# A change to a kernel

A Trainium2 kernel in Tile. Each change is traced through the code before it is run; then its result is given, and at the end why.

## The inputs

From the reference program:

~~~python
D_MODEL = 1024
BATCH = 1
SEQ = 256
DEPTH = 1
DEC_BATCH = 1
DEC_SEQ = 256
PAST_LEN = 128
GRID_W = 64
NA_HEADS = 16
NA_HEAD_DIM = 64
NA_WIDTH = NA_HEADS * NA_HEAD_DIM
WIN_R = 8
WIN_C = 16
QCB = WIN_C
KCB = 2 * WIN_C
NCB = GRID_W // QCB
SSD_EXPAND = 2
D_INNER = SSD_EXPAND * D_MODEL
SSD_HEAD_DIM = 64
SSD_HEADS = D_INNER // SSD_HEAD_DIM
SSD_GROUPS = 8
SSD_STATE = 128
SSD_CONV = 5
SSD_CHUNK = 128
CONV_CH = D_INNER + 2 * SSD_GROUPS * SSD_STATE
MEM_TOKENS = 256
MEM_HEADS = 4
MEM_HEAD_DIM = 256
MEM_WIDTH = MEM_HEADS * MEM_HEAD_DIM
N_BRANCH = 3
D_FF = 2816
IN_SIZES = (NA_WIDTH, NA_WIDTH, NA_WIDTH, MEM_WIDTH, D_INNER, CONV_CH, 2 * SSD_HEADS, N_BRANCH * D_MODEL)
IN_WIDTH = 3 * NA_WIDTH + MEM_WIDTH + D_INNER + CONV_CH + 2 * SSD_HEADS + N_BRANCH * D_MODEL
RMS_EPS = 1e-6
NEG_INF = -1e30
kernel_name = 'hybrid_na_ssd_memory_encoder'
_first_inputs = setup_inputs
_narrow_inputs = setup_inputs
~~~

The reference program's inputs, by name, type and shape:

~~~text
x_prompt: float32 [1, 256, 1024]
x_sample: float32 [1, 256, 1024]
mem_prompt: float32 [1, 256, 1024]
mem_sample: float32 [1, 256, 1024]
ffn1_norm: float32 [1, 1024]
ffn1_w_gate: float32 [1, 1024, 2816]
ffn1_w_up: float32 [1, 1024, 2816]
ffn1_w_down: float32 [1, 2816, 1024]
mix_norm: float32 [1, 1024]
w_in: float32 [1, 1024, 13376]
na_q_norm: float32 [1, 64]
na_k_norm: float32 [1, 64]
na_rpb: float32 [1, 16, 15, 31]
conv_w: float32 [1, 5, 4096]
conv_b: float32 [1, 4096]
dt_bias_f: float32 [1, 32]
dt_bias_b: float32 [1, 32]
a_log_f: float32 [1, 32]
a_log_b: float32 [1, 32]
ssd_d: float32 [1, 32]
ssd_norm: float32 [1, 2048]
mem_norm: float32 [1, 1024]
w_mem_kv: float32 [1, 1024, 2048]
mem_q_norm: float32 [1, 256]
mem_k_norm: float32 [1, 256]
w_br_na: float32 [1, 1024, 1024]
w_br_ssd: float32 [1, 2048, 1024]
w_br_mem: float32 [1, 1024, 1024]
w_out: float32 [1, 1024, 1024]
ffn2_norm: float32 [1, 1024]
ffn2_w_gate: float32 [1, 1024, 2816]
ffn2_w_up: float32 [1, 1024, 2816]
ffn2_w_down: float32 [1, 2816, 1024]
~~~

## The kernel

This version passes the check below.

~~~python
from collections import deque
import numpy as np
import concourse.bass as bass
from concourse import mybir
F32 = mybir.dt.float32
F32R = mybir.dt.float32r
I32 = mybir.dt.int32
AF = mybir.ActivationFunctionType
ALU = mybir.AluOpType
AX = mybir.AxisListType
PSUM = bass.MemoryType.PSUM
D = 1024
NT = 512
KD = 8
DFF = 2816
HALF = 11
EPS = 1e-6
MAGIC = float(0x5F3759DF)
NEG = -1e30
KEY0 = (0, 8, 24, 32)
STRIP0 = (16, 8, 8, 0)
COL_V, COL_QM, COL_Z, COL_X, COL_B, COL_C, COL_DT, COL_G = (
    2048, 3072, 4096, 6144, 8192, 9216, 10240, 10304)
def make_plan():
    s = []
    def a(kind, key, mat, col, ks=((0, 8),), m=128):
        s.append((kind, key, [(mat, k0, nk, col, m) for k0, nk in ks]))
    def quad(kind, q, mat, col):
        for c in range(4):
            s.append((kind, (q, c), [(mat, 2 * c, 2, col, 512)]))
    def ffn(f):
        for hf in range(2):
            for j in range(HALF * hf, HALF * hf + HALF):
                a("g", (f, j), f + "_w_gate", j * 128)
                a("u", (f, j), f + "_w_up", j * 128)
            k0 = HALF * hf
            for m in range(8):
                a("d", (f, hf, m), f + "_w_down", m * 128, ks=((k0, 6), (k0 + 6, 5)))
    def gate(br, j):
        a("gate", (br, j), "w_in", COL_G + 1024 * ("na", "ssd", "mem").index(br) + 128 * j)
    def branch(br, j):
        a("br", (br, j), "w_br_" + br, 128 * j, ks=((0, 8), (8, 8)) if br == "ssd" else ((0, 8),))
    ffn("ffn1")
    quad("km", 0, "w_mem_kv", 0)
    quad("km", 1, "w_mem_kv", 512)
    quad("vm", 0, "w_mem_kv", 1024)
    quad("vm", 1, "w_mem_kv", 1536)
    a("dt", 0, "w_in", COL_DT, m=64)
    quad("qm", 0, "w_in", COL_QM)
    quad("qm", 1, "w_in", COL_QM + 512)
    quad("v", 0, "w_in", COL_V)
    quad("v", 1, "w_in", COL_V + 512)
    for hf in range(2):
        quad("q", hf, "w_in", 512 * hf)
        quad("k", hf, "w_in", 1024 + 512 * hf)
    for j in range(8):
        gate("mem", j)
        branch("mem", j)
    light = [(f, j) for j in range(8) for f in (gate, branch)]
    for g in range(8):
        for i, (ct, col) in enumerate(((16 + g, COL_B + 128 * g), (24 + g, COL_C + 128 * g), (2 * g, COL_X + 256 * g),
                                       (2 * g + 1, COL_X + 256 * g + 128))):
            a("conv", (g, ct), "w_in", col)
            if i in (0, 2) and light:
                f, j = light.pop(0)
                f("na", j)
        a("z", (g, 0), "w_in", COL_Z + 256 * g)
        a("z", (g, 1), "w_in", COL_Z + 256 * g + 128)
    for j in range(8):
        gate("ssd", j)
    for j in range(8):
        branch("ssd", j)
    for m in range(8):
        a("wo", m, "w_out", m * 128)
    ffn("ffn2")
    return s
PLAN = make_plan()
CHUNKS = [c for _, _, cs in PLAN for c in cs]
OFFS = np.concatenate([[0], np.cumsum([128 * nk * m for _, _, nk, _, m in CHUNKS])])
WTOTAL = int(OFFS[-1])
PCOLS = {}
_n = 0
for _name, _w in (("ffn1", 8), ("mix", 8), ("mem", 8), ("ffn2", 8), ("cw", 160), ("cb", 32), ("qn", 1), ("kn", 1),
                  ("mqn", 2), ("mkn", 2), ("sn", 16), ("dd", 16), ("dtb", 1), ("al", 1)):
    PCOLS[_name] = _n
    _n += _w
NPAR = _n
NCONST = 128 * 9
KEEP, EARLY = 6, 4
TEMPS = set("rw e f e2 ca cb xt yq dg sq jk jn pm pmT nt npT bi st qbd kT nv mq ut".split())
class Layer:
    def __init__(self, tc, ctx, aps):
        self.tc, self.nc, self.a = tc, tc.nc, aps
        nc = self.nc
        self.T, self.V, self.S, self.G = nc.tensor, nc.vector, nc.scalar, nc.gpsimd
        pool = lambda name, bufs, **kw: ctx.enter_context(tc.tile_pool(name=name, bufs=bufs, **kw))
        self.pc = pool("pc", 1)
        self.pg = pool("pg", 58)
        self.pt = pool("pt", 21)
        self.pw = pool("pw", 3)
        self.ps_ = pool("psm", 12)
        self.pm = pool("pm", 5, space=PSUM)
        self.pd = pool("pd", 3, space=PSUM)
        self.dr = pool("dr", 1, space=bass.MemoryType.DRAM)
        self.uid = 0
        self.pending = []
        self.hold = False
        self.queue, self.active, self.done = deque(), [], set()
        self.width = 3
        self.chain = deque()
        self.n_slot = 0
        self.raw, self.split = {}, {}
        self.n_dma = self.n_split = 0
    def name(self, p):
        self.uid += 1
        return f"{p}{self.uid}"
    def g(self, dt=F32, p="g", shape=(128, 512)):
        pl = self.pt if p in TEMPS else self.pg
        return pl.tile(list(shape), dt, tag="g", name=self.name(p))
    def small(self, n, p="s"):
        return self.ps_.tile([128, n], F32, tag="s%d" % (8 if n <= 8 else 32), name=self.name(p))
    def bank(self, p="m"):
        pl = self.pm if p in "mq" else self.pd
        return pl.tile([128, 512], F32, tag="m", name=self.name(p))
    def par(self, name, i=0, rows=slice(0, 128)):
        c = PCOLS[name] + i
        return self.params[rows, c:c + 1]
    def link(self, n=1):
        while n and self.chain:
            self.chain.popleft()()
            n -= 1
    def tt(self, out, a, b, op):
        self.V.tensor_tensor(out=out, in0=a, in1=b, op=op)
        self.link()
    def ts(self, out, a, s1, op0, s2=None, op1=None):
        if op1 is None:
            self.V.tensor_scalar(out=out, in0=a, scalar1=s1, scalar2=None, op0=op0)
        else:
            self.V.tensor_scalar(out=out, in0=a, scalar1=s1, scalar2=s2, op0=op0, op1=op1)
        self.link()
    def stt(self, out, a, s, b, op0, op1):
        self.V.scalar_tensor_tensor(out=out, in0=a, scalar=s, in1=b, op0=op0, op1=op1)
        self.link()
    def act(self, out, x, f, **kw):
        self.S.activation(out=out, in_=x, func=f, **kw)
    def sub_hi(self, lo, x, hi):
        self.tt(lo, x, hi.bitcast(F32), ALU.subtract)
    def split_tile(self, x, p):
        hi, lo = self.g(F32R, p + "h"), self.g(F32R, p + "l")
        self.S.copy(hi, x)
        self.sub_hi(lo, x, hi)
        return hi, lo
    def split_gain(self, x, gain, p):
        hi, lo = self.g(F32R, p + "h"), self.g(F32R, p + "l")
        self.act(hi, x, AF.Copy, scale=gain)
        self.stt(lo, x, gain, hi.bitcast(F32), ALU.mult, ALU.subtract)
        return hi, lo
    def rsqrt(self, src, n, inv):
        v, y, t = self.small(n, "v"), self.small(n, "y"), self.small(n, "t")
        V, add = self.V, self.chain.append
        add(lambda: V.tensor_scalar(out=v, in0=src, scalar1=inv, scalar2=EPS, op0=ALU.mult, op1=ALU.add))
        add(lambda: V.tensor_scalar(out=y.bitcast(I32), in0=v.bitcast(I32), scalar1=-0.5, scalar2=MAGIC,
                                    op0=ALU.mult, op1=ALU.add))
        for _ in range(3):
            add(lambda: V.tensor_tensor(out=t, in0=y, in1=y, op=ALU.mult))
            add(lambda: V.scalar_tensor_tensor(out=t, in0=t, scalar=-0.5, in1=v, op0=ALU.mult, op1=ALU.mult))
            add(lambda: V.scalar_tensor_tensor(out=y, in0=t, scalar=1.5, in1=y, op0=ALU.add, op1=ALU.mult))
        return y
    def fetch(self, upto):
        while self.n_dma <= min(upto, len(CHUNKS) - 1):
            i = self.n_dma
            _, _, nk, _, m = CHUNKS[i]
            t = self.pw.tile([128, 1024], F32, tag="raw", name=self.name("wr"))
            src = self.a["w"][int(OFFS[i]):int(OFFS[i + 1])].rearrange("(p n) -> p n", p=128)
            self.nc.sync.dma_start(out=t[:, :nk * m], in_=src)
            self.raw[i] = t
            self.n_dma += 1
    def ahead(self, ci):
        for i in range(self.n_split, min(ci + 3, len(CHUNKS))):
            self.fetch(i + 2)
            _, _, nk, _, m = CHUNKS[i]
            n = nk * m
            t = self.raw.pop(i)
            hi = self.pw.tile([128, 1024], F32R, tag="hi", name=self.name("wh"))
            lo = self.pw.tile([128, 1024], F32R, tag="lo", name=self.name("wl"))
            self.S.copy(hi[:, :n], t[:, :n])
            self.tt(lo[:, :n], t[:, :n], hi[:, :n].bitcast(F32), ALU.subtract)
            v = lambda z: z[:, :n].rearrange("p (k m) -> p k m", k=nk)
            self.split[i] = (v(hi), v(lo))
            self.n_split = i + 1
    def later(self, key, gen, need=()):
        self.queue.append((key, gen, need, self.n_slot))
    def step(self):
        for item in list(self.active) + [None] * self.width:
            if item is None:
                if len(self.active) >= self.width or not self.queue:
                    return
                _, _, need, born = self.queue[0]
                if born == self.n_slot or not all(k in self.done for k in need):
                    return
                item = self.queue.popleft()
                self.active.append(item)
            try:
                next(item[1])
            except StopIteration:
                self.done.add(item[0])
                self.active.remove(item)
    def require(self, *keys):
        while not all(k in self.done for k in keys):
            if self.pending:
                self.evacuate()
            self.n_slot += 1
            self.step()
    def evacuate(self):
        p, self.pending = self.pending, []
        for f in p:
            f()
    def run(self):
        self.setup()
        ci = 0
        for kind, key, chunks in PLAN:
            pre = getattr(self, "pre_" + kind, None)
            if pre:
                pre(key)
            evac = getattr(self, "do_" + kind)(key, list(range(ci, ci + len(chunks))))
            ci += len(chunks)
            if not self.hold:
                self.evacuate()
            if evac:
                self.pending.append(evac)
            self.step()
            if kind == "gate" and key[0] == "ssd":
                self.step()
            self.n_slot += 1
        self.evacuate()
    def setup(self):
        nc = self.nc
        self.consts = self.pc.tile([128, NCONST], F32, name="consts")
        self.params = self.pc.tile([128, NPAR], F32, name="params")
        dma = nc.sync.dma_start
        self.x = [self.g(p="x") for _ in range(KD)]
        dma(out=self.params, in_=self.a["params"])
        self.fetch(0)
        for k in range(KD):
            dma(out=self.x[k], in_=self.a["xT"][:, k, :])
            if k == 3:
                self.fetch(1)
        self.fetch(2)
        dma(out=self.consts, in_=self.a["consts"])
        c = lambda i, n=1: self.consts[:, 128 * i:128 * (i + n)]
        self.ident, self.ones, self.gele, self.lege = c(0), c(1), c(3, 2), c(6, 2)
        self.tri = (c(2, 2), c(4, 2))
        self.namask = c(8).rearrange("p (n k) -> p n k", n=4)
        self.lots = self.pc.tile([128, 4, 64], F32, name="lots")
        self.half = self.pc.tile([128, 32], F32, name="half")
        self.merged = [None] * 8
        self.oraw = {}
        self.o = {}
        self.scr_x = self.dr.tile([KD, 128, NT], F32, name="scr_x")
        self.scr_v = self.dr.tile([NT, D], F32, name="scr_v")
        self.scr_r = self.dr.tile([2, 32, 2, 256], F32, name="scr_r")
        self.scr_o = self.dr.tile([16, 128, NT], F32, name="scr_o")
        self.ahead(-2)
        self.xs_start("ffn1")
        for k in range(KD):
            self.x_gain(k)
        self.ahead(-1)
        for k in range(KD):
            self.x_square(k)
        c0 = PCOLS["sn"]
        self.ts(self.half, self.params[:, c0:c0 + 32], 0.5, ALU.mult)
    def xs_start(self, which):
        self.xg, self.acc, self.gname = [], None, which
    def sq_tile(self, x):
        q = self.g(p="sq")
        self.act(q, x, AF.Square)
        if self.acc is None:
            self.acc = q
        else:
            self.tt(self.acc, self.acc, q, ALU.add)
    def x_gain(self, k):
        self.xg.append(self.split_gain(self.x[k], self.par(self.gname, k), "xg"))
    def x_square(self, k):
        self.sq_tile(self.x[k])
        if k == KD - 1:
            self.hold = True
            self.later(("R", self.gname), self.t_R(self.acc), ())
    def rows_to_cols(self, *accs):
        ps = self.bank("sum")
        for t in range(4):
            for i, acc in enumerate(accs):
                self.T.matmul(ps[:, t:t + 1], acc[:, t * 128:(t + 1) * 128], self.ones[:, 0:1],
                              start=i == 0, stop=i == len(accs) - 1)
        return ps
    def spread(self, col):
        dg = self.g(p="dg")
        for t in range(4):
            self.chain.append(lambda t=t: self.V.tensor_scalar(
                out=dg[:, t * 128:(t + 1) * 128], in0=self.ident, scalar1=col[:, t:t + 1], scalar2=None, op0=ALU.mult))
        return dg
    def spread_mm(self, dg):
        self.link(99)
        ps = self.bank("R")
        for t in range(4):
            s = slice(t * 128, (t + 1) * 128)
            self.T.matmul(ps[:, s], self.ones, dg[:, s], start=True, stop=True)
        return ps
    def t_R(self, acc):
        ps = self.rows_to_cols(acc)
        dg = self.spread(self.rsqrt(ps[:, 0:4], 4, 1.0 / D))
        yield
        ps = self.spread_mm(dg)
        self.R = self.g(p="R")
        self.V.tensor_copy(self.R, ps)
        self.hold = False
    def unit(self, cis, xs, m=128):
        ps = self.bank()
        n = sum(CHUNKS[c][2] for c in cis)
        i = 0
        for c in cis:
            self.ahead(c)
            wh, wl = self.split.pop(c)
            for kk in range(CHUNKS[c][2]):
                xh, xl = xs[i]
                self.T.matmul(ps[:m], wh[:, kk, :], xh, start=i == 0, stop=False)
                self.T.matmul(ps[:m], wh[:, kk, :], xl, start=False, stop=False)
                self.T.matmul(ps[:m], wl[:, kk, :], xh, start=False, stop=i == n - 1)
                i += 1
        return ps
    def quad(self, key, cis, xs):
        _, c = key
        if c == 0:
            self.qb = [self.bank("q") for _ in range(4)]
        ci, = cis
        self.ahead(ci)
        wh, wl = self.split.pop(ci)
        order = [(kk, t) for kk in range(2) for t in range(4)] if c < 3 else [(kk, t) for t in range(4) for kk in range(2)]
        for kk, t in order:
            k = 2 * c + kk
            xh, xl = (z[:, t * 128:(t + 1) * 128] for z in xs[k])
            self.T.matmul(self.qb[t], xh, wh[:, kk, :], start=k == 0, stop=False)
            self.T.matmul(self.qb[t], xl, wh[:, kk, :], start=False, stop=False)
            self.T.matmul(self.qb[t], xh, wl[:, kk, :], start=False, stop=k == KD - 1)
        return self.qb if c == 3 else None
    def do_g(self, key, cis):
        f, j = key
        if j % HALF == 0:
            self.h = []
        ps = self.unit(cis, self.xg)
        def evac():
            t = self.g(p="gp")
            self.tt(t, ps, self.R, ALU.mult)
            s = self.g(p="sl")
            self.act(s, t, AF.Silu)
            self.tt(s, s, self.R, ALU.mult)
            self.sR = s
        return evac
    def do_u(self, key, cis):
        f, j = key
        ps = self.unit(cis, self.xg)
        def evac():
            t = self.g(p="h")
            self.tt(t, ps, self.sR, ALU.mult)
            self.h.append(self.split_tile(t, "h"))
        return evac
    def pre_d(self, key):
        f, hf, m = key
        if m == 0:
            self.evacuate()
            if f == "ffn1" and hf == 1:
                self.later("mem", self.t_mem())
                self.acc = None
    def do_d(self, key, cis):
        f, hf, m = key
        ps = self.unit(cis, self.h)
        def evac():
            x = self.x[m]
            self.stt(x, ps, 0.5, x, ALU.mult, ALU.add)
            if hf == 1:
                if f == "ffn1":
                    self.sq_tile(x)
                    if m == 7:
                        self.later("u", self.t_u(self.acc))
                else:
                    self.G.dma_start(out=self.a["out"][m], in_=x)
        return evac
    def t_mem(self):
        raw = []
        for k in range(KD):
            t = self.g(p="mr")
            self.nc.sync.dma_start(out=t, in_=self.a["memT"][:, k, :])
            raw.append(t)
        yield
        self.mg, acc = [], None
        for k in range(KD):
            self.mg.append(self.split_gain(raw[k], self.par("mem", k), "mg"))
            q = self.g(p="mq")
            self.act(q, raw[k], AF.Square)
            if acc is None:
                acc = q
            else:
                self.tt(acc, acc, q, ALU.add)
            yield
        ps = self.rows_to_cols(acc)
        y = self.rsqrt(ps[:, 0:4], 4, 1.0 / D)
        self.link(99)
        self.rm = self.pc.tile([128, 4], F32, name="rm")
        self.V.tensor_copy(self.rm, y)
    def t_u(self, acc):
        yield from self.t_R(acc)
        yield
        self.u = []
        for k in range(KD):
            t = self.g(p="ut")
            self.stt(t, self.x[k], self.par("mix", k), self.R, ALU.mult, ALU.mult)
            self.u.append(self.split_tile(t, "u"))
            self.G.dma_start(out=self.scr_x[k], in_=self.x[k])
            if k % 2:
                yield
        self.x = None
    def pre_km(self, key):
        self.require("mem")
    def do_km(self, key, cis):
        qb = self.quad(key, cis, self.mg)
        if qb is None:
            return None
        q = key[0]
        def evac():
            raw = []
            for t in range(4):
                r = self.g(p="kr")
                if t % 2:
                    self.act(r, qb[t], AF.Copy, scale=self.rm[:, t:t + 1])
                else:
                    self.ts(r, qb[t], self.rm[:, t:t + 1], ALU.mult)
                raw.append(r)
            self.later(("km", q), self.t_qkm(raw, "mkn", self.o.setdefault("km", {}), q))
        evac()
    def do_vm(self, key, cis):
        qb = self.quad(key, cis, self.mg)
        if qb is None:
            return None
        def evac():
            for t in range(4):
                r = self.g(p="vm")
                if t % 2:
                    self.act(r, qb[t], AF.Copy, scale=self.rm[:, t:t + 1])
                else:
                    self.ts(r, qb[t], self.rm[:, t:t + 1], ALU.mult)
                self.o[("vm", key[0], t)] = r
        evac()
    def pre_dt(self, key):
        self.require("u")
    def do_qm(self, key, cis):
        qb = self.quad(key, cis, self.u)
        if qb is None:
            return None
        q = key[0]
        def evac():
            raw = []
            for t in range(4):
                r = self.g(p="qr")
                (self.S.copy if t % 2 else self.V.tensor_copy)(r, qb[t])
                raw.append(r)
            self.later(("qm", q), self.t_qkm(raw, "mqn", self.o.setdefault("qm", {}), q))
            for h in (2 * q, 2 * q + 1):
                for b in range(2):
                    self.later(("am", h, b), self.t_am(h, b), (("qm", q), ("km", q)))
        evac()
    def t_qkm(self, raw, gain, dst, q):
        ss = self.small(8, "ss")
        for t in range(4):
            for h in range(2):
                j = self.g(p="jk")
                self.act(j[:, :256], raw[t][:, h * 256:(h + 1) * 256], AF.Square, accum_out=ss[:, 2 * t + h:2 * t + h + 1])
        r = self.rsqrt(ss, 8, 1.0 / 256)
        yield
        self.link(99)
        for t in range(4):
            for h in range(2):
                v = raw[t][:, h * 256:(h + 1) * 256]
                self.ts(v, v, r[:, 2 * t + h:2 * t + h + 1], ALU.mult)
        yield
        for ct in range(4):
            ps = self.bank("tr")
            for t in range(4):
                s = slice(t * 128, (t + 1) * 128)
                self.T.transpose(ps[:, s], raw[t][:, ct * 128:(ct + 1) * 128], self.ident)
            o = self.g(p="qkT")
            self.ts(o, ps, self.par(gain, ct % 2), ALU.mult)
            dst[4 * q + ct] = o
            if ct % 2:
                yield
    def t_am(self, h, b):
        qT, kT = self.o["qm"], self.o["km"]
        bs = slice(b * 256, (b + 1) * 256)
        ps = self.bank("am")
        for qt in range(2):
            for ct in range(2):
                self.T.matmul(ps[:, qt * 256:(qt + 1) * 256],
                              qT[2 * h + ct][:, b * 256 + qt * 128:b * 256 + (qt + 1) * 128],
                              kT[2 * h + ct][:, bs], start=ct == 0, stop=ct == 1)
        mx, nm, sm, rc = (self.small(2, "mx") for _ in range(4))
        self.V.tensor_reduce(out=mx, in_=ps.rearrange("p (q k) -> p q k", q=2), op=ALU.max, axis=AX.X)
        self.ts(nm, mx, -1.0 / 16, ALU.mult)
        p = self.g(p="pm")
        for qt in range(2):
            self.act(p[:, qt * 256:(qt + 1) * 256], ps[:, qt * 256:(qt + 1) * 256], AF.Exp,
                     scale=1.0 / 16, bias=nm[:, qt:qt + 1], accum_out=sm[:, qt:qt + 1])
        yield
        self.V.reciprocal(rc, sm)
        for qt in range(2):
            v = p[:, qt * 256:(qt + 1) * 256]
            self.ts(v, v, rc[:, qt:qt + 1], ALU.mult)
        yield
        ps = self.bank("amT")
        for kt in range(2):
            for qt in range(2):
                self.T.transpose(ps[:, kt * 256 + qt * 128:kt * 256 + (qt + 1) * 128],
                                 p[:, qt * 256 + kt * 128:qt * 256 + (kt + 1) * 128], self.ident)
        pT = self.g(p="pmT")
        self.S.copy(pT, ps)
        yield
        ps = self.bank("amo")
        for ct in range(2):
            c0 = (h % 2) * 256 + ct * 128
            for kt in range(2):
                self.T.matmul(ps[:, ct * 256:(ct + 1) * 256], self.o[("vm", h // 2, 2 * b + kt)][:, c0:c0 + 128],
                              pT[:, kt * 256:(kt + 1) * 256], start=kt == 0, stop=kt == 1)
        for ct in range(2):
            k = ("om", 2 * h + ct)
            if k not in self.o:
                self.o[k] = (self.g(F32R, "omh"), self.g(F32R, "oml"))
            hi, lo = self.o[k]
            v = ps[:, ct * 256:(ct + 1) * 256]
            self.S.copy(hi[:, bs], v)
            self.sub_hi(lo[:, bs], v, hi[:, bs])
    def do_v(self, key, cis):
        qb = self.quad(key, cis, self.u)
        if qb is None:
            return None
        q = key[0]
        def evac():
            for t in range(4):
                r = self.g(p="vr")
                (self.S.copy if t % 2 else self.V.tensor_copy)(r, qb[t])
                self.S.dma_start(out=self.scr_v[t * 128:(t + 1) * 128, q * 512:(q + 1) * 512], in_=r)
        evac()
    def do_q(self, key, cis, which="q"):
        qb = self.quad(key, cis, self.u)
        if qb is None:
            return None
        q = key[0]
        def evac():
            raw = []
            for t in range(4):
                r = self.g(p=which + "r")
                (self.S.copy if t % 2 else self.V.tensor_copy)(r, qb[t])
                raw.append(r)
            self.o[(which, q)] = raw
            self.later((which, q), self.t_qkn(raw))
            if which == "k":
                for pr in range(4 * q, 4 * q + 4):
                    self.later(("na", pr), self.t_na(pr), (("q", q), ("k", q)))
        evac()
    def do_k(self, key, cis):
        return self.do_q(key, cis, "k")
    def t_qkn(self, raw):
        ss = self.small(32, "ns")
        for t in range(4):
            j = self.g(p="jn")
            self.act(j, raw[t], AF.Square)
            self.V.tensor_reduce(out=ss[:, 8 * t:8 * t + 8], in_=j.rearrange("p (h d) -> p h d", h=8), op=ALU.add, axis=AX.X)
        r = self.rsqrt(ss, 32, 1.0 / 64)
        yield
        self.link(99)
        for t in range(4):
            v = raw[t].rearrange("p (h d) -> p h d", h=8)
            self.tt(v, v, r[:, 8 * t:8 * t + 8].unsqueeze(2).to_broadcast([128, 8, 64]), ALU.mult)
    def t_na(self, pr):
        V, S, T = self.V, self.S, self.T
        hf, lp = divmod(pr, 4)
        vt = [self.g(p="nv").rearrange("p (n c) -> p n c", n=4) for _ in range(2)]
        sv = self.scr_v
        for b in range(2):
            for n in range(4):
                src = bass.AP(sv.tensor, sv.offset + (b * 256 + KEY0[n]) * D + pr * 128, [[64 * D, 4], [D, 32], [1, 128]])
                self.nc.sync.dma_start(out=vt[b][:, n, :], in_=src)
        st = self.g(p="st")
        self.nc.sync.dma_start(out=st[:, :192], in_=self.a["strip"][pr])
        qbd = [self.g(p="qbd") for _ in range(2)]
        for z in qbd:
            self.G.memset(z, 0.0)
        cs = slice(lp * 128, (lp + 1) * 128)
        ps = self.bank("qT")
        for t in range(4):
            T.transpose(ps[:, t * 128:(t + 1) * 128], self.o[("q", hf)][t][:, cs], self.ident)
        pv = ps.rearrange("p (b r n c) -> p b n r c", b=2, r=4, n=4)
        for b in range(2):
            qv = qbd[b].rearrange("p (n h r c) -> p n h r c", n=4, h=2, r=4)
            for h in range(2):
                rows = slice(64 * h, 64 * h + 64)
                self.ts(qv[rows, :, h, :, :], pv[rows, b], self.par("qn", 0, rows), ALU.mult)
        yield
        ps = self.bank("kT")
        for t in range(4):
            T.transpose(ps[:, t * 128:(t + 1) * 128], self.o[("k", hf)][t][:, cs], self.ident)
        kT = self.g(p="kT")
        self.act(kT, ps, AF.Copy, scale=self.par("kn"))
        bias = self.g(p="bi")
        bv = bias.rearrange("p (n r k) -> p n r k", n=4, r=4)
        sv4 = st[:, :192].rearrange("p (r k) -> p r k", r=4)
        for n in range(4):
            self.tt(bv[:, n], sv4[:, :, STRIP0[n]:STRIP0[n] + 32],
                    self.namask[:, n:n + 1, :].to_broadcast([128, 4, 32]), ALU.add)
        yield
        hi, lo = self.g(F32R, "onh"), self.g(F32R, "onl")
        self.o[("on", pr)] = (hi, lo)
        for b in range(2):
            ps = self.bank("ns")
            q4 = qbd[b].rearrange("p (n q) -> p n q", n=4)
            kv = kT[:, b * 256:(b + 1) * 256].rearrange("p (r k) -> p r k", r=4)
            for n in range(4):
                T.matmul(ps[:, n * 128:(n + 1) * 128].rearrange("p (r k) -> p r k", r=4), q4[:, n, :],
                         kv[:, :, KEY0[n]:KEY0[n] + 32], start=True, stop=True)
            t_ = self.g(p="nt")
            self.stt(t_, ps, 0.125, bias, ALU.mult, ALU.add)
            mx, sm, rc = (self.small(4, "nm") for _ in range(3))
            V.tensor_reduce(out=mx, in_=t_.rearrange("p (n k) -> p n k", n=4), op=ALU.max, axis=AX.X, negate=True)
            for n in range(4):
                v = t_[:, n * 128:(n + 1) * 128]
                self.act(v, v, AF.Exp, bias=mx[:, n:n + 1], accum_out=sm[:, n:n + 1])
            yield
            V.reciprocal(rc, sm)
            for n in range(4):
                v = t_[:, n * 128:(n + 1) * 128]
                self.ts(v, v, rc[:, n:n + 1], ALU.mult)
            yield
            ps = self.bank("nT")
            for n in range(4):
                T.transpose(ps[:, n * 128:(n + 1) * 128], t_[:, n * 128:(n + 1) * 128], self.ident)
            pT = self.g(p="npT")
            S.copy(pT, ps)
            yield
            ps = self.bank("no")
            for n in range(4):
                T.matmul(ps[:, n * 128:(n + 1) * 128], vt[b][:, n, :], pT[:, n * 128:(n + 1) * 128], start=True, stop=True)
            for h in range(2):
                rows = slice(64 * h, 64 * h + 64)
                ov = ps[rows].rearrange("p (n h q) -> p n h q", n=4, h=2)[:, :, h, :].rearrange("p n (r c) -> p n r c", r=4)
                dst = lambda z: z[rows, b * 256:(b + 1) * 256].rearrange("p (r n c) -> p n r c", r=4, n=4)
                S.copy(dst(hi), ov)
                self.tt(dst(lo), ov, dst(hi).bitcast(F32), ALU.subtract)
            if b == 0:
                yield
    def do_gate(self, key, cis):
        br, j = key
        if key == ("ssd", 0):
            self.os, self.width = {}, 4
            for g in range(EARLY):
                self.later(("os", g), self.t_os(g), (("ssd", g),))
        ps = self.unit(cis, self.u)
        def evac():
            t = self.g(p="tg")
            self.act(t, ps, AF.Tanh, scale=0.5)
            self.o[("gate", br, j)] = t
        return evac
    def pre_br(self, key):
        br, j = key
        if j:
            return
        if br == "mem":
            self.require(*[("am", h, b) for h in range(4) for b in range(2)])
            self.xo = [self.o.pop(("om", k)) for k in range(8)]
        elif br == "na":
            self.require(*[("na", p) for p in range(8)])
            self.xo = [self.o.pop(("on", k)) for k in range(8)]
        else:
            self.evacuate()
            self.u = None
            for g in range(EARLY, 8):
                self.later(("os", g), self.t_os(g), (("ssd", g),))
            self.require(*[("os", g) for g in range(8)])
            self.xo = [self.os[k] for k in range(16)]
    def do_br(self, key, cis):
        br, j = key
        if key == ("ssd", 4):
            self.x = []
            for k in range(KD):
                t = self.g(p="x2")
                self.nc.sync.dma_start(out=t, in_=self.scr_x[k])
                self.x.append(t)
        ps = self.unit(cis, self.xo)
        def evac():
            t = self.o.pop(("gate", br, j))
            if br == "mem":
                self.merged[j] = self.g(p="mg")
                self.stt(self.merged[j], t, 1.0, ps, ALU.add, ALU.mult)
                return
            self.stt(t, t, 1.0, ps, ALU.add, ALU.mult)
            m = self.merged[j]
            self.tt(m, m, t, ALU.add)
            if br == "ssd":
                self.merged[j] = self.split_tile(m, "mh")
        return evac
    def pre_wo(self, m):
        if m == 0:
            self.evacuate()
            self.xo = self.os = None
            self.xs_start("ffn2")
    def do_wo(self, m, cis):
        ps = self.unit(cis, self.merged)
        def evac():
            self.stt(self.x[m], ps, 0.5, self.x[m], ALU.mult, ALU.add)
            self.x_gain(m)
            self.x_square(m)
        return evac
    def pre_g(self, key):
        if key == ("ffn2", 0):
            self.evacuate()
            self.merged = None
    def do_dt(self, key, cis):
        ps = self.unit(cis, self.u, m=64)
        def evac():
            self.later("dt", self.t_dt(ps))
        return evac
    def t_dt(self, ps):
        V, S, T = self.V, self.S, self.T
        r = slice(0, 64)
        v, m, e, z, w = (self.g(p="dt") for _ in range(5))
        self.act(v[r], ps[r], AF.Identity, bias=self.par("dtb", 0, r))
        self.ts(m[r], v[r], 0.0, ALU.max)
        self.stt(e[r], v[r], -1.0, v[r], ALU.mult, ALU.min)
        self.act(e[r], e[r], AF.Exp)
        yield
        self.ts(w[r], e[r], 2.0, ALU.add)
        V.reciprocal(w[r], w[r])
        self.tt(z[r], e[r], w[r], ALU.mult)
        yield
        self.tt(w[r], z[r], z[r], ALU.mult)
        self.ts(e[r], w[r], 1.0 / 15, ALU.mult)
        for k in (13, 11, 9, 7, 5, 3):
            self.stt(e[r], e[r], 1.0 / k, w[r], ALU.add, ALU.mult)
            if k == 9:
                yield
        self.stt(e[r], e[r], 1.0, z[r], ALU.add, ALU.mult)
        self.stt(v[r], e[r], 2.0, m[r], ALU.mult, ALU.add)
        ea = self.small(2, "ea")
        self.act(ea[r, 0:1], self.par("al", 0, r), AF.Exp)
        self.ts(w[r], v[r], ea[r, 0:1], ALU.mult, -1.0, ALU.mult)
        yield
        ps = self.bank("dtT")
        for t in range(4):
            s = slice(t * 128, (t + 1) * 128)
            T.transpose(ps[:, t * 128:t * 128 + 64], v[r, s], self.ident[r, 0:64])
            T.transpose(ps[:, t * 128 + 64:(t + 1) * 128], w[r, s], self.ident[r, 0:64])
        tk = self.pc.tile([128, 4, 128], F32, name="tokd")
        V.tensor_copy(tk.rearrange("p t c -> p (t c)"), ps)
        self.tok = tk
        yield
        rs = self.g(p="rs").rearrange("p (b l) -> p b l", b=2)
        for b in range(2):
            ps = self.bank("row")
            pv = ps.rearrange("p (c d l) -> p c d l", c=2, d=2)
            for c in range(2):
                T.matmul(pv[r, c], tk[:, 2 * b + c, 64:128], self.tri[c], start=True, stop=True)
            for d in range(2):
                q = slice(32 * d, 32 * d + 32)
                V.tensor_copy(rs[q, b, :].rearrange("p (c l) -> p c l", c=2), pv[q, :, d, :])
        for d in range(2):
            self.G.dma_start(out=self.scr_r[:, :, d, :].rearrange("b h l -> h b l"), in_=rs[32 * d:32 * d + 32])
        yield
        ps = self.bank("loc")
        pv = ps[:, :256].rearrange("p (t c) -> p t c", t=4)
        for t in range(4):
            for d in range(2):
                T.matmul(pv[:, t, 32 * d:32 * d + 32], self.tri[t % 2][:, 128 * d:128 * d + 128],
                         tk[:, t, 64 + 32 * d:96 + 32 * d], start=True, stop=True)
        V.tensor_copy(self.lots, pv)
    def do_conv(self, key, cis):
        g, ct = key
        ps = self.unit(cis, self.u)
        def evac():
            y = self.g(p="cv")
            cw = lambda k: self.par("cw", 5 * ct + k)
            self.act(y, ps, AF.Identity, scale=cw(2), bias=self.par("cb", ct))
            yv, pv = (z.rearrange("p (b l) -> p b l", b=2) for z in (y, ps))
            for k in (0, 1, 3, 4):
                d = k - 2
                o = slice(max(0, -d), 256 - max(0, d))
                i = slice(max(0, d), 256 - max(0, -d))
                self.stt(yv[:, :, o], pv[:, :, i], cw(k), yv[:, :, o], ALU.mult, ALU.add)
            t = self.g(p="ct")
            self.act(t, y, AF.Tanh, scale=0.5)
            self.stt(y, t, 1.0, y, ALU.add, ALU.mult)
            self.o[("cv", ct)] = y
            if ct == 2 * g + 1:
                self.later(("ssd", g), self.t_ssd(g), ("dt",))
        return evac
    def do_z(self, key, cis):
        g, i = key
        ps = self.unit(cis, self.u)
        def evac():
            t = self.g(p="zt")
            self.act(t, ps, AF.Tanh, scale=0.5)
            self.stt(t, t, 1.0, ps, ALU.add, ALU.mult)
            self.o[("z", g, i)] = t
        return evac
    def rows(self, g, i, b, hp):
        t = self.g(p="rw")
        sr = self.scr_r
        src = bass.AP(sr.tensor, sr.offset + (b * 32 + 4 * g + 2 * i + hp) * 512, [[0, 128], [1, 512]])
        self.nc.sync.dma_start(out=t, in_=src)
        return t.rearrange("p (d l) -> p d l", d=2)
    def t_ssd(self, g):
        V, S, T = self.V, self.S, self.T
        order = [(0, 0), (0, 1), (1, 0), (1, 1)]
        heads = [(i, b, hp) for i, b in order for hp in range(2)]
        rw = {n: self.rows(g, *heads[n]) for n in range(2)}
        xs = [self.o.pop(("cv", 2 * g + i)) for i in range(2)]
        bm, cm = self.o.pop(("cv", 16 + g)), self.o.pop(("cv", 24 + g))
        xt = []
        for i in range(2):
            ps = self.bank("xT")
            for t in range(4):
                s = slice(t * 128, (t + 1) * 128)
                T.transpose(ps[:, s], xs[i][:, s], self.ident)
            x = self.g(p="xt")
            S.copy(x, ps)
            xt.append(x)
        yield
        ca, cb = [], self.g(p="cb").rearrange("p (b c l) -> p b c l", b=2, c=2)
        two = lambda m: m.rearrange("p (c l) -> p c l", c=2)
        for b in range(2):
            ps = self.bank("CB")
            for st in range(2):
                T.matmul(ps[:, st * 256:(st + 1) * 256], bm[:, b * 256 + st * 128:b * 256 + (st + 1) * 128],
                         cm[:, b * 256:(b + 1) * 256], start=True, stop=True)
            pv = ps.rearrange("p (k l) -> p k l", k=4)
            c = self.g(p="ca").rearrange("p (k l) -> p k l", k=4)
            self.stt(c[:, 0:4:3, :], pv[:, 0:4:3, :], 0.125, two(self.lege), ALU.mult, ALU.mult)
            self.stt(cb[:, b], pv[:, 0:4:3, :], 0.125, two(self.gele), ALU.mult, ALU.mult)
            self.act(c[:, 1:3, :], pv[:, 1:3, :], AF.Copy, scale=0.125)
            ca.append(c)
        yield
        e2s = {}
        def first(r, i, b, hp):
            if hp == 0:
                e2s[i, b] = self.g(p="e2").rearrange("p (h k l) -> p h k l", h=2, k=2)
            e2 = e2s[i, b] if hp == 0 else e2s.pop((i, b))
            h = 4 * g + 2 * i + hp
            t0, t1 = 2 * b, 2 * b + 1
            dt = lambda t, d: self.tok[:, t, 32 * d + h:32 * d + h + 1]
            lc = lambda t, d: self.lots[:, t, 32 * d + h:32 * d + h + 1]
            e, f = (self.g(p=n).rearrange("p (k l) -> p k l", k=4) for n in "ef")
            rf, rb = r[:, 0, :], r[:, 1, :]
            neg = lambda out, x, bias: self.act(out, x, AF.Relu, scale=-1.0, bias=bias)
            neg(e[:, 0:2], rf, lc(t0, 0))
            neg(e[:, 2:4], rb, lc(t1, 1))
            neg(e2[:, hp, 0], rb[:, :128], lc(t0, 1))
            neg(e2[:, hp, 1], rf[:, 128:], lc(t1, 0))
            self.ts(f[:, 0:2], ca[b][:, 0:2], dt(t0, 0), ALU.mult)
            self.act(f[:, 2:4], ca[b][:, 2:4], AF.Copy, scale=dt(t1, 1))
            self.stt(f[:, 0], cb[:, b, 0], dt(t0, 1), f[:, 0], ALU.mult, ALU.add)
            self.stt(f[:, 3], cb[:, b, 1], dt(t1, 0), f[:, 3], ALU.mult, ALU.add)
            return e, e2[:, hp], f
        def second(e, e2, f):
            self.tt(e[:, 0:4:3], e[:, 0:4:3], e2, ALU.max)
            self.act(e, e, AF.Exp, scale=-1.0)
        def third(e, e2, f):
            self.tt(f, f, e, ALU.mult)
        ws, y = {}, []
        yb = None
        for n in range(10):
            if n < 6:
                rw[n + 2] = self.rows(g, *heads[n + 2])
            if n >= 3 and n % 2:
                i, b, _ = heads[n - 3]
                w = [ws.pop(n - 3), ws.pop(n - 2)]
                if b == 0:
                    yb = self.bank("y")
                for st in range(2):
                    for hp in range(2):
                        T.matmul(yb[64 * hp:64 * hp + 64, b * 256:(b + 1) * 256],
                                 xt[i][:, (2 * b + st) * 128 + 64 * hp:(2 * b + st) * 128 + 64 * hp + 64],
                                 w[hp][2][:, 2 * st:2 * st + 2, :], start=st == 0, stop=st == 1)
            if 1 <= n < 9:
                second(*ws[n - 1])
            if n < 8:
                ws[n] = first(rw.pop(n), *heads[n])
            if 1 <= n < 9:
                third(*ws[n - 1])
            if n in (5, 9):
                v = xs[i]
                c = 16 + 2 * g + i
                self.stt(v, v, self.half[:, c:c + 1], yb, ALU.mult, ALU.add)
                self.tt(v, v, self.o.pop(("z", g, i)), ALU.mult)
                q = self.g(p="yq")
                self.act(q, v, AF.Square)
                y.append(q)
            yield
        ps = self.rows_to_cols(*y)
        dg = self.spread(self.rsqrt(ps[:, 0:4], 4, 1.0 / 1024))
        yield
        ps = self.spread_mm(dg)
        for i in range(2):
            v = xs[i]
            self.stt(v, v, self.half[:, 2 * g + i:2 * g + i + 1], ps, ALU.mult, ALU.mult)
            if g < KEEP:
                self.G.dma_start(out=self.scr_o[2 * g + i], in_=v)
            else:
                self.oraw[2 * g + i] = v
    def t_os(self, g):
        for k in (2 * g, 2 * g + 1):
            t = self.oraw.pop(k, None)
            if t is None:
                t = self.g(p="or")
                self.nc.sync.dma_start(out=t, in_=self.scr_o[k])
            self.os[k] = self.split_tile(t, "os")
        return
        yield
def layer_kernel(tc, aps):
    from contextlib import ExitStack
    with ExitStack() as ctx:
        lay = Layer(tc, ctx, aps)
        if True:
            lay.run()
def layout(inp):
    f = lambda n: np.asarray(inp[n], dtype=np.float32)
    mats = {n: f(n)[0] for n in ("ffn1_w_gate", "ffn1_w_up", "ffn1_w_down", "w_in", "w_mem_kv", "w_br_na", "w_br_ssd",
                                 "w_br_mem", "w_out", "ffn2_w_gate", "ffn2_w_up", "ffn2_w_down")}
    w = np.empty((WTOTAL,), np.float32)
    for (mat, k0, nk, col, m), o0, o1 in zip(CHUNKS, OFFS[:-1], OFFS[1:]):
        blk = mats[mat][k0 * 128:(k0 + nk) * 128, col:col + m].reshape(nk, 128, m)
        w[o0:o1].reshape(128, nk, m)[:] = blk.transpose(1, 0, 2)
    def chan(a, b):
        t = np.concatenate([f(a)[0], f(b)[0]], axis=0).T
        return np.ascontiguousarray(t.reshape(KD, 128, NT).transpose(1, 0, 2))
    p = np.zeros((128, NPAR), np.float32)
    def put(name, arr):
        p[:arr.shape[0], PCOLS[name]:PCOLS[name] + arr.shape[1]] = arr
    cols = lambda v: v.reshape(-1, 128).T
    put("ffn1", cols(f("ffn1_norm")[0]))
    put("mix", cols(f("mix_norm")[0]))
    put("mem", cols(f("mem_norm")[0]))
    put("ffn2", cols(f("ffn2_norm")[0]))
    put("cw", f("conv_w")[0].reshape(5, 32, 128).transpose(2, 1, 0).reshape(128, 160))
    put("cb", cols(f("conv_b")[0]))
    put("qn", np.tile(f("na_q_norm")[0], 2)[:, None])
    put("kn", np.tile(f("na_k_norm")[0], 2)[:, None])
    put("mqn", cols(f("mem_q_norm")[0]))
    put("mkn", cols(f("mem_k_norm")[0]))
    put("sn", cols(f("ssd_norm")[0]))
    put("dd", cols(np.repeat(f("ssd_d")[0], 64)))
    put("dtb", np.concatenate([f("dt_bias_f")[0], f("dt_bias_b")[0]])[:, None])
    put("al", np.concatenate([f("a_log_f")[0], f("a_log_b")[0]])[:, None])
    i = np.arange(128)
    c = np.zeros((128, NCONST), np.float32)
    j, l = i[:, None], i[None]
    tri = [j == l, np.ones((128, 128)), -1.0 * (j > l), j >= l, j <= l, -1.0 * (j < l), j <= l, j >= l]
    for k, t in enumerate(tri):
        c[:, 128 * k:128 * (k + 1)] = t
    n, kc = np.arange(4), np.arange(32)
    qcol = n[None, :] * 16 + (i % 16)[:, None]
    kcol = np.array(KEY0)[:, None] + kc[None]
    start = np.clip(qcol - 8, 0, 48)
    ok = (kcol[None] >= start[:, :, None]) & (kcol[None] < start[:, :, None] + 16)
    c[:, 1024:1152] = np.where(ok, 0.0, NEG).reshape(128, 128)
    rpb = f("na_rpb")[0]
    h = i // 64
    r = i // 16 % 4
    rel = np.clip(np.arange(48)[None] - (i % 16)[:, None] - 1, 0, 30)
    row = np.arange(4)[None] - r[:, None] + 7
    strip = np.stack([rpb[(2 * pr + h)[:, None, None], row[:, :, None], rel[:, None, :]] for pr in range(8)])
    return {"w": w, "xT": chan("x_prompt", "x_sample"), "memT": chan("mem_prompt", "mem_sample"), "params": p,
            "consts": c, "strip": np.ascontiguousarray(strip.reshape(8, 128, 192))}
def build(arrays):
    import concourse.bacc as bacc
    import concourse.tile as tile
    nc = bacc.Bacc("TRN2", target_bir_lowering=False, num_devices=1)
    aps = {n: nc.dram_tensor("in_" + n, a.shape, F32, kind="ExternalInput").ap() for n, a in arrays.items()}
    aps["out"] = nc.dram_tensor("out_0", (KD, 128, NT), F32, kind="ExternalOutput").ap()
    with tile.TileContext(nc) as tc:
        layer_kernel(tc, aps)
    return nc
def kernel(**inputs):
    from concourse.bass_utils import run_bass_kernel_spmd as run
    arrays = layout(inputs)
    nc = build(arrays)
    r = run(nc, [{"in_" + n: a for n, a in arrays.items()}], core_ids=[0])
    y = np.asarray(r.results[0]["out_0"]).reshape(D, NT)
    t = np.ascontiguousarray(y.T)
    return t[None, :256].copy(), t[None, 256:].copy()
~~~

## The check

Each version is built for the chip and then run in the instruction-level simulator with its race detector on. The run must end, and the outputs must be finite and agree with the reference within bounds. A version can fail by a data race, a semaphore race, a deadlock, NaN or inf, wrong values, a read of memory that it has not written, or a refusal by the build. The simulator fills memory that was never written with NaN and refuses most reads of bytes that still belong to an earlier tile. Tile gives a tile its slot at its first write; tiles of one tag take their slots in the order in which the code first writes them, while other ready work may be reordered; a deadlock over slots is found when the kernel is built. The race detector takes semaphore waits and drains, with what follows from them, as order. Queue order serves between TensorE's matmuls and transposes, except in the row-tile case below; on another engine it does not order a compute instruction's write after an earlier compute instruction's read, whatever the distance. It also counts as data races, when nothing orders them, two engines on one PSUM bank and 32-partition quadrant, reads included; two matmuls from different row tiles of one tiling mode into one bank and quadrant; and two Pool instructions in which different Q7 cores both read or both write the same 16 partitions, the cores being counted from each operand's start partition. A wait on an engine's compute instruction covers its earlier compute instructions. Most reads of SBUF or PSUM bytes last written under another tensor's name are refused, padding included.

## Change 1, to the kernel above

~~~diff
--- before.py
+++ after.py
@@ -87,7 +87,8 @@
 NPAR = _n
 NCONST = 128 * 9
 KEEP, EARLY = 6, 4
-TEMPS = set("rw e f e2 ca cb xt yq dg sq jk jn pm pmT nt npT bi st qbd kT nv mq ut".split())
+TEMPS = set("rw ca cb xt yq dg sq jk jn pm pmT nt npT bi st qbd kT nv mq ut".split())
+TEMPS2 = set("e f e2".split())
 class Layer:
     def __init__(self, tc, ctx, aps):
         self.tc, self.nc, self.a = tc, tc.nc, aps
@@ -96,7 +97,8 @@
         pool = lambda name, bufs, **kw: ctx.enter_context(tc.tile_pool(name=name, bufs=bufs, **kw))
         self.pc = pool("pc", 1)
         self.pg = pool("pg", 58)
-        self.pt = pool("pt", 21)
+        self.pt = pool("pt", 13)
+        self.pu = pool("pu", 8)
         self.pw = pool("pw", 3)
         self.ps_ = pool("psm", 12)
         self.pm = pool("pm", 5, space=PSUM)
@@ -115,7 +117,7 @@
         self.uid += 1
         return f"{p}{self.uid}"
     def g(self, dt=F32, p="g", shape=(128, 512)):
-        pl = self.pt if p in TEMPS else self.pg
+        pl = self.pu if p in TEMPS2 else self.pt if p in TEMPS else self.pg
         return pl.tile(list(shape), dt, tag="g", name=self.name(p))
     def small(self, n, p="s"):
         return self.ps_.tile([128, n], F32, tag="s%d" % (8 if n <= 8 else 32), name=self.name(p))
~~~

### Trace

1. The diff, in order.
 - `TEMPS` loses `e f e2`; a new set `TEMPS2` holds those three prefixes.
 - Pool `pt` goes from 21 buffers to 13; a new SBUF pool `pu` gets 8. The tag is "g" in each, with 128x512 F32 tiles (2 KiB per partition).
 - `g()` picks `pu`, then `pt`, then `pg` by prefix. PSUM, semaphores, shapes and indices are untouched.

2. Space and operands: 21 slots before and 13 + 8 = 21 after, so the SBUF sum is unchanged. All tiles keep their dtype and memory, and each name keeps its writer, so no operand becomes illegal.

3. Does `pu` hold with 8? In `t_ssd`, at even n, `first` adds e, f and e2. Just before it, e[n-1], f[n-2] and f[n-1] are live, and the old e2 was last read by `second(n-1)`. That makes 6. At odd n the matmul has read f[n-3] and f[n-2] first, so 5 are live. For n=0 the count is 3.

4. Overlap of two `t_ssd`: `conv` for ct == 2g+1 recurs every 8 plan entries (4 conv, 2 light, 2 z), and one `t_ssd` takes 14 steps. The newer one at n=0 therefore meets the older one at n=8, where only f6 and f7 remain: 2 + 3 = 5. At n=9 the older one releases both before the newer one runs n=1 and reaches 5. The double `step()` in the ssd gates advances both equally. The peak is 6 of 8, so `pu` closes.

5. Does `pt` hold with 13? Its other users include `t_na`, which uses none of e, f, e2 and so gains nothing from `pu`. Live tiles of one `t_na`:
 - step 1: `vt` 2 (nv), `st` 1, `qbd` 2 = 5 at the yield;
 - step 2: adds kT and bi, peaking at 7, then 6 once `st` is read;
 - steps 3 to 5: 6; step 6: 4; steps 7 to 10: 3 or fewer.

6. How many `t_na` run at once? `self.width = 3`, and `step` walks `list(self.active) + [None] * self.width`, starting a queued item for each None while there is room. Let t0 be the slot of the last `qm` 0 chunk. The last chunks then fall at: qm1 t0+4, v t0+8 and t0+12, q0 t0+16, k0 t0+20.
 - qm 0 takes 5 steps, about t0+1 to t0+5. Three `t_am` of 4 steps run t0+5 to t0+8.
 - `am(1,1)` and qm 1 start at t0+8, and qm 1 ends at t0+12. The next three `t_am` run t0+12 to t0+15, and the last ends near t0+18.
 - q 0 takes 2 steps, t0+17 and t0+18. k 0 is queued at t0+20 with `na` 0 to 3 behind it and runs t0+21 and t0+22.
 - At t0+22 k 0 finishes, the needs `("q", 0), ("k", 0)` are met, and the three Nones start na 0, na 1 and na 2 in the same `step` call.

7. Could earlier work shift this? `dt` and km tasks may delay the `t_am` by a few slots, but a gap of roughly three slots precedes k 0. If the three started staggered, sums such as 5 + 6 + 3 = 14 would still pass 13, with eight `na` tasks queued in blocks of four.

8. Slots at t0+22, in code order: na 0 writes 5 (5 held), na 1 writes 5 (10), na 2 writes nv, nv, st (13). Then `self.G.memset(z, 0.0)` on na 2's first `qbd` is the first write of a 14th tile. The old 21 covered 15 here and 6 + 6 + 7 = 19 in step 2.

9. Can any of the 13 be released first?
 - na 0's `st` is last read by the adds that write `bias`, a `pt` tile first written after na 2's `qbd`.
 - Its `qbd` is last read by matmuls that also read `kT`, another later `pt` tile.
 - Its `nv` is read with `pT`, later still.
 - na 1 and na 2 are alike.
 First writes of one tag keep code order, so none of these can pass the memset. The memset waits for a release whose readers wait for slots behind the memset: a cycle.

10. Other `pt` users, briefly: `t_am` holds a pm or pmT tile each, `jk`/`jn`/`ut`/`mq`/`sq` are transient or an accumulator plus one, and none nears 13 before the `na` tasks. No new unordered access or unwritten read was found.

11. Weighing: the `pu` side closes at 6 of 8. The `pt` side needs 15 where 13 exist, whatever the engine timing, because generator order is fixed in Python. The forecast is a slot deadlock found when the kernel is built, ahead of any numerical result.

Verdict before the run: it deadlocks (chance of passing: 4 in 100).

### Result

The version deadlocked.

~~~text
DeadlockException: Deadlock detected!
Tile qbd945_4924 (needed by I-4926, InstMemset from kernel.py::595) is waiting for a slot of tag 'g' of pool 'pt' (bufs=13); all of that tag's slots are held by nv930_4862, nv931_4863, nv936_4887, nv937_4888, nv942_4912, nv943_4913, qbd933_4874, qbd934_4875, qbd939_4899, qbd940_4900, st932_4872, st938_4897, st944_4922.
Tile kT957_4991 (needed by I-4992, InstMatmult from kernel.py::609) is waiting for a slot of tag 'm' of pool 'pd' (bufs=3); all of that tag's slots are held by kT951_4967, kT954_4979, qT947_4928.
Tile m1036_5378 (needed by I-5385, InstMatmult from kernel.py::327) is waiting for a slot of tag 'm' of pool 'pm' (bufs=5); all of that tag's slots are held by m1032_5332, q988_5092, q989_5093, q990_5094, q991_5095.
Tile wh1049_5435 (needed by I-5437, InstTensorCopy from kernel.py::188) is waiting for a slot of tag 'hi' of pool 'pw' (bufs=3); all of that tag's slots are held by wh1011_5251, wh1034_5335, wh1038_5381.
Tile wr1078_5550 (needed by I-5551, InstDMACopy from kernel.py::177) is waiting for a slot of tag 'raw' of pool 'pw' (bufs=3); all of that tag's slots are held by wr1033_5333, wr1037_5379, wr1048_5433.
If the tiles on a line above must be live at the same time, raise bufs= for their tag or give some of them another tag.
  line 991, in kernel: nc = build(arrays)
  line 985, in build: with tile.TileContext(nc) as tc:
~~~

## Trying a fix

Steps 8 and 9 already found it: `qbd945_4924` is na 2's first `qbd`, the 14th tile for `pt` (bufs=13), held by six `nv`, four `qbd` and three `st`. The six `nv` can leave `pt`; `pu` stands idle during these tasks.

~~~diff
--- before.py
+++ after.py
@@ -88,6 +88,6 @@
 NCONST = 128 * 9
 KEEP, EARLY = 6, 4
-TEMPS = set("rw ca cb xt yq dg sq jk jn pm pmT nt npT bi st qbd kT nv mq ut".split())
-TEMPS2 = set("e f e2".split())
+TEMPS = set("rw ca cb xt yq dg sq jk jn pm pmT nt npT bi st qbd kT mq ut".split())
+TEMPS2 = set("e f e2 nv".split())
 class Layer:
     def __init__(self, tc, ctx, aps):
~~~

Three `t_na` put 6 `nv` into `pu`, within 8. In `pt` each keeps at most 4 tiles at a yield and 5 while writing `bias`, so 4 + 4 + 5 = 13 fits with nothing spare. `pre_br` requires every na before the first ssd is queued, so `nv` never meets e, f, e2. Two overlapping `t_ssd` need about 10 in `pt`. Space is unchanged. The risk is a miscount at that exact 13. Chance of passing: 92 in 100.

The patched version passed the check.

The run bears out that 13 slots in `pt` and 8 in `pu` suffice once `nv` moves, though the patched version was not run on a chip. The patch cures the fault for the check and keeps the split, the sizes and three `t_na` at once. By the count it leaves no spare slot in `pt` when three `t_na` run in step, and it leaves `pu` no longer reserved for e, f and e2.

## Why change 1 failed

The rule comes from the statement of the check: tiles of one tag are first written in code order. A full pool can therefore never be relieved by a reader that itself needs a later tile of that tag. Before the change these same `t_na` lines were protected by `pool("pt", 21)`, since three tasks in step peak at 6 + 6 + 7 = 19. The waits listed for `pd`, `pm` and `pw` are likely the backlog of the first.

On a chip. The build stops while the instructions are being ordered, so no program exists and nothing reaches a chip.

The trace in hindsight. Steps 8 and 9 decided it, and both hold: the 14th tile of `pt` had no earlier release. The result settles the doubt of step 7, since the three tasks stood together, each at its first step, when the pool ran out. The passing run of the patched version also shows that `pu` suffices with 8, even with the six `nv` added, because they and e, f, e2 are live at different times. In `pt` the peak of three `t_na` falls from 19 to 4 + 4 + 5 = 13.

To carry over. When a pool is split or made smaller, even at a constant total, recount the peak of each remaining user, above all generator tasks that one scheduler call can start together and that use none of the tiles moved out. Then check whether every holder's last reader needs a later tile of the same tag.
